# A change to a kernel

A Trainium2 kernel in Tile. Each change is traced through the code before it is run; then its result is given, and at the end why.

## The inputs

From the reference program:

~~~python
D_MODEL = 1024
BATCH = 1
SEQ = 2048
DEPTH = 1
SSM_WIDTH = D_MODEL // 2
SSM_GROUP = 16
SSM_GROUPS = SSM_WIDTH // SSM_GROUP
SSM_STATE = 64
ATTN_HEADS = 8
ATTN_HEAD_DIM = 64
ATTN_WIDTH = ATTN_HEADS * ATTN_HEAD_DIM
Q_BLOCK = 128
LN_EPS = 1e-5
DEEPNORM_ALPHA = (2.0 * DEPTH) ** 0.25
DEEPNORM_BETA = (8.0 * DEPTH) ** -0.25
IN_SPLITS = (SSM_WIDTH, SSM_WIDTH, ATTN_WIDTH, ATTN_WIDTH, ATTN_WIDTH, ATTN_HEADS,
             ATTN_WIDTH, D_MODEL, D_MODEL)
IN_COLS = sum(IN_SPLITS)
kernel_name = "hybrid_s5_fox_gated_deepnorm"
~~~

The reference program's inputs, by name, type and shape:

~~~text
x: float32 [1, 2048, 1024]
c: float32 [1, 1024]
w_ada: float32 [1, 1024, 3072]
b_ada: float32 [1, 3072]
w_in: float32 [1, 1024, 5128]
b_f: float32 [1, 8]
lam_re: float32 [1, 32, 64]
lam_im: float32 [1, 32, 64]
log_dt: float32 [1, 32]
ssm_b_re: float32 [1, 32, 64, 16]
ssm_b_im: float32 [1, 32, 64, 16]
ssm_c_re: float32 [1, 32, 16, 64]
ssm_c_im: float32 [1, 32, 16, 64]
ssm_d: float32 [1, 512]
w_glu: float32 [1, 512, 1024]
w_proj_ssm: float32 [1, 512, 1024]
w_proj_attn: float32 [1, 512, 1024]
w_out: float32 [1, 1024, 1024]
ln_g: float32 [1, 1024]
ln_b: float32 [1, 1024]
~~~

## The kernel

This version passes the check below. Parts that the changes do not touch are left out, as marked.

~~~python
from contextlib import ExitStack
import concourse.bass as bass
import concourse.tile as tile
from concourse import mybir
from concourse._compat import with_exitstack
from concourse.masks import make_identity
F32 = mybir.dt.float32
F32R = mybir.dt.float32r
I32 = mybir.dt.int32
AF = mybir.ActivationFunctionType
ALU = mybir.AluOpType
AX = mybir.AxisListType
PSUM = bass.MemoryType.PSUM
S = 2048
D = 1024
NW = 4
WT = 512
KD = D // 128
NG = 32
GH = 16
CL = 8
NCH = S // CL
CW = WT // CL
NH = 8
DH = 64
ALPHA = 2.0 ** 0.25
EPS = 1e-5
NEG = 1.0e30
PI_2 = 1.5707963267948966
PI_A = 1.5703125
PI_B = 4.837512969970703e-4
PI_C = 7.549790126404332e-8
PKN = 163
C_XS, C_ZS, C_Q, C_K, C_V, C_F, C_ZA, C_GS, C_GA = 0, 512, 1024, 1536, 2048, 2560, 2568, 3080, 4104
class Model:
    LAT = dict(pe=dict(dve=230, act=270, pool=260, pe=0), dve=dict(pe=190, act=150, pool=130, dve=125),
               act=dict(pe=190, dve=198, pool=110, act=0), pool=dict(pe=190, dve=155, act=175, pool=100))
    def lat(self, e, by):
        return self.LAT.get(e, {}).get(by, 70.0)
    def __init__(self):
        self.t = dict(pe=0.0, dve=0.0, act=0.0, pool=0.0, sp=0.0, dma=0.0)
        self.wr, self.ac = {}, {}
        self.slots, self.count = {}, {}
        self.held = []
    def tile(self, pool, shape, dtype, tag=None, bufs=1, name=None):
        if tag is None:
            return pool.tile(shape, dtype, name=name)
# ... lines 48 to 53 left out
        t = pool.tile(shape, dtype, tag=tag, bufs=bufs, name=name)
        self.slots[key] = t.tensor.name
        self.ac[t.tensor.name] = {"sp" if e == "in" else e: end for e, end in self.ac.get(old, {}).items()}
        return t
    @staticmethod
    def aps(kw):
        rd, wt = [], []
        for k, v in kw.items():
            if isinstance(v, bass.AP) and v.space != bass.MemoryType.DRAM:
                (wt if k in ("out", "accum_out") else rd).append(v.tensor.name)
        return rd, wt
# ... lines 65 to 105 left out
        by = n * o.shape[0] * 4
# ... lines 107 to 122 left out
    def settle(self, rd, wt, dma=False):
        for h in [h for h in self.held if any(n in h[2] for n in rd)
                  or any(n in h[1] or (not dma and n in h[2]) for n in wt)]:
            if h in self.held:
                self.release(h)
    def release(self, h):
        self.held.remove(h)
        h[3]()
    def flush(self, now):
        for h in [h for h in self.held if h[0] <= now]:
            if h in self.held:
                self.release(h)
    def merge(self, streams):
        live = [[g, 0.0] for g in streams]
        def pump(e):
            try:
                e[1] = next(e[0])
            except StopIteration:
                live.remove(e)
        while live:
            now = self.t["pe"]
            self.flush(now)
            best = None
            for e in live:
                r = e[1]() if callable(e[1]) else e[1]
                if r is None:
                    continue
                if r <= now + 1:
                    best = (r, e)
                    break
                if best is None or r < best[0]:
                    best = (r, e)
            assert best is not None, "no stream can go on"
            self.t["pe"] = max(now, best[0])
            pump(best[1])
        self.flush(float("inf"))
class Engine:
    def __init__(self, model, name, eng):
        self.m, self.name, self.eng = model, name, eng
    def __getattr__(self, op):
        fn = getattr(self.eng, op)
        def call(**kw):
            self.m.settle(*self.m.aps(kw), dma=self.name == "sp")
            self.m.run(self.name, op, kw)
            return fn(kw["out"], 0.0) if op == "memset" else fn(**kw)
        return call
    def when(self, **kw):
        d = self.m.deps(self.name, kw)
        return d if self.name in ("pe", "sp") else max(d, self.m.t[self.name])
    def soon(self, op, /, **kw):
        yield self.when(**kw)
        getattr(self, op)(**kw)
    def later(self, op, /, **kw):
        rd, wt = self.m.aps(kw)
        self.m.settle(rd, wt, dma=True)
        self.m.held.append((self.m.deps(self.name, kw), rd, wt, lambda: getattr(self, op)(**kw)))
@with_exitstack
def hybrid_layer(ctx: ExitStack, tc: tile.TileContext, x, c, w_ada, b_ada, w_in, b_f, lam_re, lam_im,
# ... lines 181 to 183 left out
    M = Model()
    T = M.tile
    pe, dve, act, pool, sp = (Engine(M, n, e) for n, e in (
        ("pe", nc.tensor), ("dve", nc.vector), ("act", nc.scalar), ("pool", nc.gpsimd), ("sp", nc.sync)))
    def scratch(name, shape):
        if scr is not None and name in scr:
            return scr[name]
        return nc.dram_tensor(name, shape, F32, kind="Internal").ap()
# ... lines 192 to 203 left out
    h_sc = scratch("h_sc", (512, S))
    ms_sc = scratch("ms_sc", (D, S))
    oz_sc = scratch("oz_sc", (512, S))
    def pl(es, name, bufs=1, **kw):
        return es.enter_context(tc.tile_pool(name=name, bufs=bufs, reuse_waits="tile", **kw))
    def pround(o, i):
        pool.tensor_scalar(out=o, in0=i, scalar1=1.0, scalar2=1.0, op0=ALU.mult, op1=ALU.mult)
    def f32(t):
        return t.bitcast(F32)
# ... lines 213 to 215 left out
    ident = const.tile([128, 128], F32, name="ident")
    maskb = const.tile([128, 128], F32, name="maskb")
    mods = const.tile([128, 24], F32, name="mods")
    cact = const.tile([128, KD], F32, name="cact")
    bt = const.tile([128, 24], F32, name="bt")
    psp = pl(ctx, "psp", space=PSUM)
# ... lines 222 to 228 left out
    fz = stg.tile([128, 16, 8], F32, name="fz")
    bfb = stg.tile([128, 8], F32, name="bfb")
    utp = pl(esl, "ut01")
    uh = [[utp.tile([128, WT], F32R, name=f"uh{w}_{k}") for k in range(KD)] for w in range(2)]
    ul = [[utp.tile([128, WT], F32R, name=f"ul{w}_{k}") for k in range(KD)] for w in range(2)]
# ... lines 234 to 237 left out
    def ps_tile(n=[0]):
        n[0] += 1
        tag, bufs = (("acc", 1) if n[0] % 4 == 0 else ("sc", 3))
        return T(psp, [128, 512], F32, tag=tag, bufs=bufs, name="pp")
    def pt_tile():
        return T(psp, [128, 512], F32, tag="pt", bufs=2, name="pt")
    def bg_tile():
        return T(psp, [128, 512], F32, tag="bg", bufs=2, name="bg")
    def load_wide(col, n):
        raw = T(wpa, [128, KD, 264], F32, tag="raw", bufs=1, name="raw")
        sp.later("dma_start", out=raw[:, :, 0:n], in_=w_in2[:, col:col + n].rearrange("(k p) n -> p k n", p=128))
        return raw
    def split_wide(raw, n):
        hi = T(wpa, [128, KD, 264], F32R, tag="hi", bufs=2, name="hi")
        lo = T(wpa, [128, KD, 264], F32R, tag="lo", bufs=2, name="lo")
        for k0 in range(0, KD, 2):
            s = (slice(None), slice(k0, k0 + 2), slice(0, n))
            act.activation(out=hi[s], in_=raw[s], func=AF.Copy)
            pool.tensor_sub(out=lo[s], in0=raw[s], in1=f32(hi[s]))
        return hi, lo
# ... lines 258 to 271 left out
    done = dict(ln=[0] * NW, mods=0, tr=0, lo=0, w=0)
    def until(f):
        return lambda: 0.0 if f() else None
    def modulation():
        cth = adp.tile([128, KD], F32, name="cth")
        act.activation(out=cth, in_=cact, func=AF.Tanh, scale=0.5)
        one = adp.tile([128, 1], F32, name="one")
# ... lines 279 to 283 left out
        def products(kt):
            wt = wts[kt]
            pr = T(adp, [128, 2, 256], F32, tag="pr", bufs=2, name="pr")
            for i in range(2):
                yield from act.soon("activation", out=pr[:, i], in_=wt[:, 6 + i], func=AF.Identity,
                                    scale=cact[:, 6 + i:7 + i])
            yield from pool.soon("tensor_add", out=pr[:, 0], in0=pr[:, 0], in1=pr[:, 1])
            prs.append(pr)
# ... lines 292 to 327 left out
    def column_sums(acc, n, c0):
        for g in range(n // 512):
            ps = ps_tile()
            yield pe.when(out=ps, in_=acc)
            for i in range(4):
                pe.transpose(out=ps[:, i * 128:(i + 1) * 128], in_=acc[:, (4 * g + i) * 128:(4 * g + i + 1) * 128],
                             identity=ident)
            o = mods[:, c0 + 4 * g:c0 + 4 * g + 4]
            dve.tensor_reduce(out=o, in_=ps.rearrange("p (a b) -> p a b", b=128), axis=AX.X, op=ALU.add)
        e = c0 + n // 128
        dve.tensor_add(out=mods[:, c0:e], in0=mods[:, c0:e], in1=bt[:, c0:e])
    def load_ada(kt):
        wt = T(adp, [128, KD, 256], F32, tag="wada", bufs=4, name="wada")
        for i in range(2):
            c0 = i * D + kt * 128
            sp.later("dma_start", out=wt[:, :, i * 128:(i + 1) * 128],
                     in_=w_ada[0][:, c0:c0 + 128].rearrange("(k p) n -> p k n", p=128))
        wts.append(wt)
    def load_w(kt):
        raw = T(adp, [128, 512], F32, tag="wk", bufs=4, name="wk")
        sp.later("dma_start", out=raw, in_=w_in2[kt * 128:(kt + 1) * 128, C_XS:C_XS + 512])
        wrows.append(raw)
    wts, wrows, xq, lo_q = [], [], [], []
    def load_x(i):
        if i in (6, 7):
            xt = adp.tile([128, D], F32, name=f"xt{i}")
        else:
            xt = T(lnp, [128, D], F32, tag="xt", bufs=6, name="xt")
        sp.later("dma_start", out=xt, in_=x2[i * 128:(i + 1) * 128, :])
        xq.append(xt)
# ... lines 358 to 377 left out
    def modulated():
        for w in range(NW):
            yield until(lambda: len(units) > w)
            xts = units[w]
            for kt in range(KD):
# ... lines 383 to 388 left out
                if w == 2 and kt == 0:
                    esad.close()
                    utq = pl(esl, "ut23")
                    for w_ in range(2, 4):
                        uh.append([utq.tile([128, WT], F32R, name=f"uh{w_}_{k}") for k in range(KD)])
                        ul.append([utq.tile([128, WT], F32R, name=f"ul{w_}_{k}") for k in range(KD)])
# ... lines 395 to 405 left out
    def low_parts():
        for n in range(32):
            yield until(lambda: lo_q)
            w, kt, ut = lo_q.pop(0)
            if w:
                yield from dve.soon("tensor_copy", out=uh[w][kt], in_=ut)
            yield from (pool if w == 0 or kt % 2 else dve).soon("tensor_sub", out=ul[w][kt], in0=ut, in1=f32(uh[w][kt]))
            done["ln"][w] = kt + 1
            done["lo"] = n + 1
# ... lines 415 to 494 left out
    def load_narrow(col):
        raw = T(wpb, [128, KD, 128], F32, tag="raw", bufs=2, name="raw")
        sp.later("dma_start", out=raw, in_=w_in2[:, col:col + 128].rearrange("(k p) n -> p k n", p=128))
        return raw
    def split_narrow(raw):
        hi = T(wpb, [128, KD, 128], F32R, tag="hi", bufs=2, name="hi")
        lo = T(wpb, [128, KD, 128], F32R, tag="lo", bufs=2, name="lo")
        for k0 in (0, 4):
            pround(hi[:, k0:k0 + 4], raw[:, k0:k0 + 4])
            pool.tensor_sub(out=lo[:, k0:k0 + 4], in0=raw[:, k0:k0 + 4], in1=f32(hi[:, k0:k0 + 4]))
        return hi, lo
    def projections():
        jobs = []
        for kind, col, n in (("k", C_K, 4), ("q", C_Q, 4), ("zs", C_ZS, 4), ("za", C_ZA, 4),
                             ("gs", C_GS, 8), ("ga", C_GA, 8)):
            for m in range(n):
                jobs.append((kind, m, col + 128 * m))
        raws = {2: load_narrow(jobs[2][2]), 3: load_narrow(jobs[3][2])}
        ws = {2: split_narrow(raws.pop(2))}
        for j, (kind, m, col) in enumerate(jobs):
            if 2 < j + 2 < len(jobs) and j + 2 not in raws and j + 2 > 3:
                raws[j + 2] = load_narrow(jobs[j + 2][2])
            if j < 2:
                (hi, lo), c0 = wk[0], 128 * j
            else:
                (hi, lo), c0 = ws.pop(j), 0
            for w in range(NW):
                ps = ps_tile()
                for kt in range(KD):
                    a, b = hi[:, kt, c0:c0 + 128], lo[:, kt, c0:c0 + 128]
                    yield pe.when(out=ps, a=a, b=b)
                    pe.matmul(out=ps, lhsT=a, rhs=uh[w][kt], start=(kt == 0), stop=False)
                    pe.matmul(out=ps, lhsT=a, rhs=ul[w][kt], start=False, stop=False)
                    pe.matmul(out=ps, lhsT=b, rhs=uh[w][kt], start=False, stop=(kt == KD - 1))
                if w == 0 and j + 1 in raws:
                    ws[j + 1] = split_narrow(raws.pop(j + 1))
                tk = slice(w * WT, (w + 1) * WT)
                if kind in "qk":
                    sc = 0.125 if kind == "q" else 1.0
                    dst = q_sc if kind == "q" else k_sc
                    st = T(stg, [128, 2, 512], F32, tag="st", bufs=2, name="st")
                    act.activation(out=st[:, 0].bitcast(F32R), in_=ps, func=AF.Copy, scale=sc)
                    dve.scalar_tensor_tensor(out=st[:, 1].bitcast(F32R), in0=ps, scalar=sc, in1=st[:, 0],
                                             op0=ALU.mult, op1=ALU.subtract)
                    sp.later("dma_start", out=dst[:, m * 128:(m + 1) * 128, tk].rearrange("a c t -> c a t"), in_=st)
                else:
                    st = T(stg, [128, 2, 512], F32, tag="st", bufs=2, name="st")
                    act.activation(out=st[:, 0], in_=ps, func=AF.Tanh, scale=0.5)
                    dst = {"za": za_sc, "zs": zs_sc, "gs": gs_sc, "ga": ga_sc}[kind]
                    if kind[0] == "z":
                        dve.scalar_tensor_tensor(out=st[:, 1], in0=st[:, 0], scalar=1.0, in1=ps, op0=ALU.add,
                                                 op1=ALU.mult)
                    sp.later("dma_start", out=dst[m * 128:(m + 1) * 128, tk], in_=st[:, int(kind[0] == "z")])
            if j == 1:
                M.flush(float("inf"))
                eswa.close()
                done["wide"] = True
        done["proj"] = True
    def forget_bias():
        with ExitStack() as es:
# ... lines 555 to 557 left out
            ab, e, s, s2, r = (fp.tile([128, n], F32, name=f"f{i}") for i in range(5))
# ... lines 559 to 572 left out
            one = fp.tile([8, 512], F32, name="fone")
            nc.vector.memset(one, 1.0)
            prev = None
            for w in range(NW):
# ... lines 577 to 580 left out
                row = fp.tile([8, 512], F32, name=f"frow{w}")
# ... lines 582 to 588 left out
    def gate():
        with ExitStack() as es:
            gp = pl(es, "gp", side="right")
            acc = gp.tile([128, D], F32, name="gacc")
# ... lines 593 to 605 left out
    def ssm_params():
        with ExitStack() as es:
            p0 = pl(es, "spp", side="right")
            pk = p0.tile([128, NG, PKN], F32, name="pk")
            uv = p0.tile([128, 4, NG], F32, name="uv")
# ... lines 611 to 613 left out
            def t32():
                n_t[0] += 1
                return p.tile([32, 64], F32, name=f"t32_{n_t[0]}")
            lr, li = t32(), t32()
            ldt = p.tile([32, 1], F32, name="ldt")
# ... lines 619 to 624 left out
            dve.tensor_scalar(out=arg, in0=li, scalar1=ldt, scalar2=None, op0=ALU.mult)
            def rnd(o, i, scale):
                dve.tensor_scalar(out=o, in0=i, scalar1=scale, scalar2=12582912.0, op0=ALU.mult, op1=ALU.add)
                dve.tensor_scalar(out=o, in0=o, scalar1=-12582912.0, scalar2=None, op0=ALU.add)
# ... lines 629 to 638 left out
            def horner(o, co):
                dve.tensor_scalar(out=o, in0=r2, scalar1=co[0], scalar2=co[1], op0=ALU.mult, op1=ALU.add)
                for k in co[2:]:
                    dve.tensor_mul(out=o, in0=o, in1=r2)
                    dve.tensor_scalar(out=o, in0=o, scalar1=k, scalar2=None, op0=ALU.add)
# ... lines 644 to 654 left out
            def lin(o, p0_, q0, p1, q1, sub):
                dve.tensor_mul(out=a, in0=p0_, in1=q0)
                dve.tensor_mul(out=b, in0=p1, in1=q1)
                (dve.tensor_sub if sub else dve.tensor_add)(out=o, in0=a, in1=b)
# ... lines 659 to 662 left out
            NP = 21
            Q = p.tile([32, NP, 128], F32, name="Qp")
# ... lines 665 to 688 left out
            def put(o, t, s_lo, s_hi):
                for hf, s in ((0, s_lo), (1, s_hi)):
                    dve.tensor_scalar(out=o[:, hf * 64:(hf + 1) * 64], in0=t, scalar1=s, scalar2=None, op0=ALU.mult)
# ... lines 692 to 700 left out
            Z = p.tile([32, 2, 128], F32, name="Zp")
# ... lines 702 to 718 left out
            with ExitStack() as es2:
                pb = pl(es2, "spb", side="right")
                bs = pb.tile([128, NG, GH], F32, name="bs")
                bw = pb.tile([128, NG, GH], F32, name="bw")
                t1 = pb.tile([128, NG, GH], F32, name="t1")
# ... lines 724 to 746 left out
            ta_ = [p0.tile([128, NG, 8], F32, name=f"ta{i}") for i in range(2)]
            u_ = [p0.tile([128, NG], F32, name=f"u{i}") for i in range(2)]
# ... lines 749 to 774 left out
    def side():
# ... lines 776 to 780 left out
        sq["dsk"] = p.tile([16, NG], F32, name="dsk")
        sp.dma_start(out=sq["dsk"], in_=ssm_d[0].rearrange("(g h) -> h g", h=GH))
        sq["kp"] = p.tile([16, 2, 240], F32, name="kp")
        nc.gpsimd.memset(sq["kp"], 0.0)
        sq["sign"] = p.tile([128, 1], F32, name="sgn")
# ... lines 786 to 792 left out
    def stage_l():
        yield until(lambda: sq["ready"])
        p = sq["p"]
        for g in range(NG):
            yield until(lambda: sq["c"] >= g - 3 and sq["x"] >= g - 1)
            pk = T(p, [128, PKN], F32, tag="pk", bufs=4, name="pkg")
            xr = T(p, [128, NCH], F32, tag="xr", bufs=2, name="xr")
            yield sp.when(out=pk, b=xr)
            sp.dma_start(out=pk, in_=pk_sc[g])
            sp.dma_start(out=xr, in_=x_sc[g * GH:(g + 1) * GH].rearrange("h j c -> (h j) c"))
            sq["st"][g] = dict(pk=pk, xr=xr)
    def stage_a():
        yield until(lambda: sq["ready"])
        p, sign = sq["p"], sq["sign"]
        for g in range(NG):
# ... lines 808 to 811 left out
            def bc(t, n):
                return t.unsqueeze(2).to_broadcast([128, n, GH])
            def bm(t, n):
                return t.unsqueeze(1).to_broadcast([128, n, GH])
            def gj(t):
                return t.unsqueeze(1).to_broadcast([128, GH, CL])
            def gh(t):
                return t.unsqueeze(2).to_broadcast([128, GH, CL])
            G = T(p, [128, GH, CL], F32, tag="G", bufs=1, name="G")
            t1 = T(p, [128, GH, CL], F32, tag="t1", bufs=1, name="t1")
            CA = T(p, [128, 9, GH], F32, tag="CA", bufs=1, name="CA")
# ... lines 823 to 889 left out
    def stage_t():
        for g in range(NG):
            yield until(lambda: g in sq["st"] and "tx" in sq["st"][g] and sq["d"] >= g - 1)
            p, d = sq["p"], sq["st"][g]
            TT = T(p, [128, 2, 128], F32R, tag="T", bufs=2, name="T")
            tx = d["tx"]
            yield from act.soon("activation", out=TT.rearrange("p a (h t) -> p a t h", h=GH),
                                in_=tx.rearrange("p a (t h) -> p a t h", h=GH), func=AF.Copy)
            d["t"] = (TT[:, 0, :], TT[:, 1, :])
            sq["t"] = g + 1
    def mm3(ps, a, b, start, stop):
        pe.matmul(out=ps, lhsT=a[0], rhs=b[0], start=start, stop=False)
        pe.matmul(out=ps, lhsT=a[0], rhs=b[1], start=False, stop=False)
        pe.matmul(out=ps, lhsT=a[1], rhs=b[0], start=False, stop=stop)
    def swap(o, i):
        yield act.when(out=o, in_=i)
        for a, b in ((0, 64), (64, 0)):
            act.activation(out=o[a:a + 64, :], in_=i[b:b + 64, :], func=AF.Copy)
    def stage_c():
        for g in range(NG):
# ... lines 910 to 912 left out
            U = ps[:, 0:NCH]
# ... lines 914 to 948 left out
    def stage_d():
        for g in range(NG):
# ... lines 951 to 953 left out
            Y = ps[:, 0:NCH]
# ... lines 955 to 967 left out
    at = dict(k={}, v={}, f={}, n=0, q={}, qr=0)
    rounds = [(h, p_) for h in range(NH) for p_ in range(8)]
    RING = 6
    def load_keys():
        h, j = divmod(at["n"], 4)
        at["n"] += 1
        ks = T(at["p"], [128, 512], F32R, tag="ks", bufs=RING, name="ks")
        vs = T(at["p"], [128, 4, 128], F32R, tag="vs", bufs=RING, name="vs")
        fb = T(at["p"], [128, 512], F32, tag="fb", bufs=RING, name="fb")
        tk = slice(j * 512, (j + 1) * 512)
        for a in range(2):
            sp.dma_start(out=f32(ks[a * 64:(a + 1) * 64]), in_=k_sc[a, h * 64:(h + 1) * 64, tk])
        sp.dma_start(out=fb, in_=f_sc[h:h + 1, tk].to_broadcast([128, 512]))
        sp.dma_start(out=f32(vs), in_=v_sc[h, tk, :].rearrange("(n p) e -> p n e", p=128))
        at["k"][h, j], at["v"][h, j], at["f"][h, j] = ks, vs, fb
    def load_q():
        r = at["qr"]
        at["qr"] += 1
        h, p_ = rounds[r]
        qd = T(at["p"], [128, 2, 256], F32R, tag="qd", bufs=3, name="qd")
        for hf in range(2):
            sp.dma_start(out=f32(qd[hf * 64:(hf + 1) * 64]),
                         in_=q_sc[:, h * 64:(h + 1) * 64, p_ * 256:(p_ + 1) * 256].rearrange("a d t -> d a t"))
        at["q"][r] = qd
    esat, esb = ExitStack(), ExitStack()
    def pools():
        nonlocal atp, bgp
        yield until(lambda: done.get("ssm"))
        if stop >= 2:
            at["p"] = pl(esat, "atin", side="right")
# ... lines 998 to 1000 left out
            load_keys()
        yield until(lambda: done.get("proj"))
        M.flush(float("inf"))
        eswb.close()
        esl.close()
        if stop < 2:
            return
        bgp = pl(esb, "bgp")
        atp = pl(esat, "atp", side="right")
        done["at"] = done["bg"] = True
    atp = bgp = None
    NCK = 24
    WR = 10
    ck = dict(tiles={}, jobs=0)
    def weight_chunks():
        order = [(w_glu, 4 + i // 2 if i % 2 == 0 else i // 2) for i in range(8)]
        order += [(w_proj_ssm, i) for i in range(8)] + [(w_proj_attn, i) for i in range(8)]
        yield until(lambda: done.get("bg"))
        raws = []
        def load():
            if order:
                src, i = order.pop(0)
                raw = T(bgp, [128, 4, 128], F32, tag="wraw", bufs=2, name="wraw")
                sp.later("dma_start", out=raw, in_=src[0][:, i * 128:(i + 1) * 128].rearrange("(k p) n -> p k n", p=128))
                raws.append(raw)
        load()
        for n in range(NCK):
            yield until(lambda: n < WR or n - WR in ck["free"])
            load()
            raw = raws.pop(0)
            hi = T(bgp, [128, 4, 128], F32R, tag="wh", bufs=WR, name="wh")
            lo = T(bgp, [128, 4, 128], F32R, tag="wl", bufs=WR, name="wl")
            yield from pool.soon("tensor_scalar", out=hi, in0=raw, scalar1=1.0, scalar2=1.0, op0=ALU.mult,
                                 op1=ALU.mult)
            yield from pool.soon("tensor_sub", out=lo, in0=raw, in1=f32(hi))
            ck["tiles"][n] = (hi, lo)
    ck["free"] = set()
    def mm4(ps, n, bh, bl, o=slice(None)):
        hi, lo = ck["tiles"][n]
        for kt in range(4):
            yield until(lambda: len(bl) > kt)
            yield pe.when(out=ps, a=hi, b=lo, c=bh[kt], d=bl[kt])
            pe.matmul(out=ps, lhsT=hi[:, kt, :], rhs=bh[kt][:, o], start=(kt == 0), stop=False)
            pe.matmul(out=ps, lhsT=hi[:, kt, :], rhs=bl[kt][:, o], start=False, stop=False)
            pe.matmul(out=ps, lhsT=lo[:, kt, :], rhs=bh[kt][:, o], start=False, stop=(kt == 3))
        ck["jobs"] += 1
    act_in = {}
    def inputs():
        yield until(lambda: done.get("bg"))
        order = [(kind, w, kt) for kind in (("y", "h", "o") if stop > 2 else ("y", "h")) for w in range(NW)
                 for kt in range(4)]
        raws = []
        def load():
            kind, w, kt = order.pop(0)
            rv = T(bgp, [128, WT], F32, tag="yr", bufs=2, name="yr")
            r = slice(kt * 128, (kt + 1) * 128)
            if kind == "y":
                rv = rv.rearrange("p (t c) -> p t c", t=CL)
                src = y_sc[r, :, w * CW:(w + 1) * CW]
            else:
                src = (h_sc if kind == "h" else oz_sc)[r, w * WT:(w + 1) * WT]
            sp.later("dma_start", out=rv, in_=src)
            raws.append((kind, w, kt, rv))
        def there():
            kind, w, kt = order[0]
            return kind == "y" or (kind == "h" and w < done.get("glu", 0)) or (kind == "o" and w < done.get("oz", 0))
        while order or raws:
            while order and len(raws) < 2 and there():
                load()
            if not raws:
                yield until(there)
                continue
            kind, w, kt, rv = raws.pop(0)
            if kt == 0:
                act_in[kind, w] = ([], [])
            hs, lq = act_in[kind, w]
            yield until(lambda: done.get("used", 0) >= len(act_in) - 2)
            hi = T(bgp, [128, WT], F32R, tag="bh", bufs=8, name="bh")
            lo = T(bgp, [128, WT], F32R, tag="bl", bufs=8, name="bl")
            hv, lv, fv = hi, lo, f32(hi)
            if kind == "y":
                hv, lv, fv = (t.rearrange("p (c t) -> p t c", t=CL) for t in (hi, lo, f32(hi)))
            if kind == "y" and w == 0:
                yield from act.soon("activation", out=hv, in_=rv, func=AF.Copy)
            else:
                yield from pool.soon("tensor_scalar", out=hv, in0=rv, scalar1=1.0, scalar2=1.0, op0=ALU.mult,
                                     op1=ALU.mult)
            yield from pool.soon("tensor_sub", out=lv, in0=rv, in1=fv)
            hs.append(hi)
            lq.append(lo)
    sides, side_q = [], []
    def load_side():
        kind, w, m = sides.pop(0)
        zt = T(bgp, [128, 512], F32, tag="zt", bufs=3, name="zt")
        r = slice(m * 128, (m + 1) * 128)
        if kind == "o":
            tk = slice(w * 256, (w + 1) * 256)
            sp.later("dma_start", out=zt[:, 0:256], in_=ga_sc[r, tk])
            sp.later("dma_start", out=zt[:, 256:512], in_=ms_sc[r, tk])
        else:
            sp.later("dma_start", out=zt, in_=(zs_sc if kind == "y" else gs_sc)[r, w * WT:(w + 1) * WT])
        side_q.append(zt)
    def next_side():
        while sides and len(side_q) < 2:
            if sides[0][0] == "o" and (done.get("used", 0) < 8 or stop < 3):
                break
            load_side()
        return side_q.pop(0)
    def background():
        sides.extend([("y", w, m) for w in range(NW) for m in range(4)] +
                     [("h", w, m) for w in range(NW) for m in range(8)] +
                     [("o", u, m) for u in range(8) for m in range(8)])
        for w in range(NW):
            yield until(lambda: ("y", w) in act_in)
            bh, bl = act_in["y", w]
            tk = slice(w * WT, (w + 1) * WT)
            for m in range(4):
                zt = next_side()
                pb, pa = bg_tile(), bg_tile()
                yield until(lambda: 2 * m + 1 in ck["tiles"])
                yield from mm4(pb, 2 * m, bh, bl)
                yield from mm4(pa, 2 * m + 1, bh, bl)
                if w == NW - 1:
                    ck["free"] |= {2 * m, 2 * m + 1}
                th = T(bgp, [128, 512], F32, tag="th", bufs=2, name="th")
                act.activation(out=th, in_=pb, func=AF.Tanh, scale=0.25)
                yield dve.when(out=th)
                dve.scalar_tensor_tensor(out=th, in0=th, scalar=1.0, in1=pa, op0=ALU.add, op1=ALU.mult)
                yield from pool.soon("tensor_mul", out=th, in0=th, in1=zt)
                sp.later("dma_start", out=h_sc[m * 128:(m + 1) * 128, tk], in_=th)
            done["used"] = done.get("used", 0) + 1
            M.flush(float("inf"))
            done["glu"] = w + 1
        for w in range(NW):
            yield until(lambda: ("h", w) in act_in)
            bh, bl = act_in["h", w]
            tk = slice(w * WT, (w + 1) * WT)
            for m in range(8):
                zt = next_side()
                ps = bg_tile()
                yield until(lambda: 8 + m in ck["tiles"])
                yield from mm4(ps, 8 + m, bh, bl)
                if w == NW - 1:
                    ck["free"].add(8 + m)
                yield dve.when(out=zt, in_=zt)
                dve.scalar_tensor_tensor(out=zt, in0=zt, scalar=1.0, in1=ps, op0=ALU.add, op1=ALU.mult)
                sp.later("dma_start", out=ms_sc[m * 128:(m + 1) * 128, tk], in_=zt)
            done["used"] += 1
            if w == NW - 1:
                M.flush(float("inf"))
        if stop < 3:
            return
        yield until(lambda: "fin" in done)
        fin = done["fin"]
        for u in range(8):
            w, o = u // 2, slice((u % 2) * 256, (u % 2) * 256 + 256)
            yield until(lambda: ("o", w) in act_in)
            bh, bl = act_in["o", w]
            mg[u] = []
            for m in range(8):
                zt = next_side()
                gt, mt = zt[:, 0:256], zt[:, 256:512]
                ps = bg_tile()
                yield until(lambda: 16 + m in ck["tiles"] and 8 * u + m - MR < done.get("mused", 0))
                yield from mm4(ps[:, 0:256], 16 + m, bh, bl, o)
                mh = T(fin, [128, 256], F32R, tag="mh", bufs=MR, name="mh")
                ml = T(fin, [128, 256], F32R, tag="ml", bufs=MR, name="ml")
                yield dve.when(out=gt, in_=gt)
                dve.scalar_tensor_tensor(out=gt, in0=gt, scalar=1.0, in1=ps[:, 0:256], op0=ALU.add, op1=ALU.mult)
                dve.tensor_add(out=mt, in0=mt, in1=gt)
                yield from act.soon("activation", out=mh, in_=mt, func=AF.Copy)
                yield from dve.soon("tensor_sub", out=ml, in0=mt, in1=f32(mh))
                mg[u].append((mh, ml))
            if u % 2:
                done["used"] += 1
    MR = 12
    AHEAD = 64
    EC = 512
    mg = {}
    box = {}
    exps = []
    def scores():
        fds = {}
        yield until(lambda: done.get("at"))
        def share(r):
            h, p_ = rounds[r]
            return AHEAD * (36 * h + p_ * (p_ + 1) / 2) / (36 * NH) - 3
        def diag(r):
            h, p_ = rounds[r]
            fd = T(atp, [128, 2, 128], F32, tag="fd", bufs=3, name="fd")
            o = (p_ % 2) * 256
            pool.tensor_add(out=fd, in0=at["f"][h, p_ // 2][:, o:o + 256].rearrange("p (b k) -> p b k", b=2),
                            in1=maskb.unsqueeze(1).to_broadcast([128, 2, 128]))
            fds[r] = fd
        for r, (h, p_) in enumerate(rounds):
            yield until(lambda: done.get("tt", 0) >= r - 2)
            yield until(lambda: ck["jobs"] >= share(r))
            if at["qr"] < min(r + 3, len(rounds)):
                load_q()
            if at["n"] < 4 * NH and at["n"] <= 4 * h + p_ // 2 + 2 and (at["n"] - RING) // 4 < (done.get("tt", 0)) // 8:
                load_keys()
            yield until(lambda: (h, p_ // 2) in at["k"] or keys_wait(r))
            if r not in fds:
                diag(r)
            qd = at["q"].pop(r)
            srow = T(atp, [128, 2, S], F32, tag="srow", bufs=3, name="srow")
            mx = T(atp, [128, 2, 5], F32, tag="mx", bufs=3, name="mx")
# ... lines 1208 to 1213 left out
            for qb in range(2):
                i = 2 * p_ + qb
                slot = 0
                for b in range(nb):
# ... lines 1218 to 1227 left out
                    for c0, c1, bias in ((0, off, fb[:, 0:max(off, 1)]), (off, off + 128, fds[r][:, qb, :])):
                        if c1 > c0 and c1 <= 512:
                            dve.tensor_tensor_reduce(out=srow[:, qb, 512 * b + c0:512 * b + c1], in0=ps[:, c0:c1],
                                                     in1=bias, scale=1.0, scalar=-3.0e38, op0=ALU.subtract,
                                                     op1=ALU.max, accum_out=mx[:, qb, slot:slot + 1])
                            slot += 1
                dve.tensor_reduce(out=nm[:, qb:qb + 1], in_=mx[:, qb, 0:slot], axis=AX.X, op=ALU.max, negate=True)
                exps.append((r, qb, i, srow, nm, ls, li, lb))
                if qb == 0 and r + 1 < len(rounds) and (rounds[r + 1][0], rounds[r + 1][1] // 2) in at["f"]:
                    diag(r + 1)
            done["qk"] = r + 1
    def keys_wait(r):
        if (at["n"] - RING) // 4 < done.get("tt", 0) // 8 or at["n"] < RING:
            load_keys()
        return rounds[r][0] * 4 + rounds[r][1] // 2 < at["n"]
    def exponentials():
        while True:
            yield lambda: 0.0 if exps or done.get("qk", 0) == len(rounds) else None
            if not exps:
                return
            r, qb, i, srow, nm, ls, li, lb = exps.pop(0)
            n = 128 * (i + 1)
            for j, c0 in enumerate(range(0, n, EC)):
# ... lines 1251 to 1262 left out
    def weights_times_v():
        for r, (h, p_) in enumerate(rounds):
            yield until(lambda: r in box)
            srow, lb = box.pop(r)
            za = T(atp, [64, 256], F32, tag="za", bufs=2, name="za")
            sp.dma_start(out=za, in_=za_sc[h * 64:(h + 1) * 64, p_ * 256:(p_ + 1) * 256])
            nt = p_ + 1
            pend, t, acc, first = [], 0, None, True
            pt = None
            while t < nt or pend:
                rt = rp = None
                if t < nt and len(pend) < 3:
                    if pt is None:
                        pt = pt_tile()
                    rt = pe.when(out=pt, in_=srow)
                if pend:
                    if acc is None:
                        acc = T(psp, [128, 512], F32, tag="acc", bufs=1, name="acc")
                    rp = pe.when(out=acc, a=pend[0][1], b=pend[0][2], c=lb)
                r_ = min(v for v in (rt, rp) if v is not None)
                yield r_
                if rp is None or (rt is not None and rt <= rp):
                    last = t == nt - 1
                    ph = T(atp, [128, 512], F32R, tag="ph", bufs=3, name="ph")
# ... lines 1287 to 1304 left out
                else:
                    t_, ph, plo = pend.pop(0)
                    if first:
                        for qb in range(2):
# ... lines 1309 to 1311 left out
                    for kt in range(2):
                        v = at["v"][h, t_ // 2][:, 2 * (t_ % 2) + kt, :]
                        c = slice((kt ^ (t_ == nt - 1)) * 256, (kt ^ (t_ == nt - 1)) * 256 + 256)
                        pe.matmul(out=acc[:, 0:256], lhsT=v, rhs=ph[:, c], start=(t_ == 0 and kt == 0), stop=False)
                        pe.matmul(out=acc[:, 0:256], lhsT=v, rhs=plo[:, c], start=False,
# ... lines 1317 to 1319 left out
            ol = T(atp, [64, 256], F32, tag="ot", bufs=2, name="ot")
            act.activation(out=o, in_=acc[0:64, :], func=AF.Copy)
            act.activation(out=ol, in_=acc[64:128, 0:256], func=AF.Copy)
            fins.append((r, o, ol, za))
        yield until(lambda: done.get("fins", 0) == len(rounds))
        M.flush(float("inf"))
        esat.close()
        done["at"] = None
    fins = []
    def normalize():
        while done.get("fins", 0) < len(rounds):
            yield until(lambda: fins)
            r, o, ol, za = fins.pop(0)
            h, p_ = rounds[r]
            v = o[:, 0:256]
            yield from pool.soon("tensor_add", out=v, in0=v, in1=ol)
            yield from pool.soon("tensor_mul", out=v, in0=v, in1=o[:, 256:512])
            yield from pool.soon("tensor_mul", out=v, in0=v, in1=za)
            sp.later("dma_start", out=oz_sc[h * 64:(h + 1) * 64, p_ * 256:(p_ + 1) * 256], in_=v)
            if h == NH - 1 and p_ % 2:
                M.flush(float("inf"))
                done["oz"] = p_ // 2 + 1
            done["fins"] = r + 1
    def output():
        yield until(lambda: done.get("at", 0) is None)
        fin = pl(ctx_r, "fin")
        done["fin"] = fin
        wo = [[fin.tile([128, KD, 512], F32R, name=f"wo{a}{i}") for i in range(2)] for a in "hl"]
        rows = [fin.tile([128, D], F32, name=n) for n in ("gtb", "lgb", "lbb")]
        raws = []
        def load(n):
            raw = T(fin, [128, 512], F32, tag="wor", bufs=2, name="wor")
            sp.later("dma_start", out=raw, in_=w_out[0][(n % KD) * 128:(n % KD + 1) * 128,
                                                       (n // KD) * 512:(n // KD + 1) * 512])
            raws.append(raw)
        load(0)
        for i in range(2):
            for k in range(KD):
                if i * KD + k + 1 < 2 * KD:
                    load(i * KD + k + 1)
                raw = raws.pop(0)
                yield from act.soon("activation", out=wo[0][i][:, k], in_=raw, func=AF.Copy)
                yield from dve.soon("tensor_sub", out=wo[1][i][:, k], in0=raw, in1=f32(wo[0][i][:, k]))
        for t, src in zip(rows, (gt_sc, ln_g, ln_b)):
            sp.dma_start(out=t, in_=src.to_broadcast([128, D]))
        gtb, lgb, lbb = rows
        done["rows"] = lgb, lbb
        for u in range(8):
            for i in range(2):
                t0 = u * 256 + i * 128
                xt = T(fin, [128, D], F32, tag="xt", bufs=1, name="xt3")
                rt = T(fin, [128, D], F32, tag="rt", bufs=2, name="rt3")
                sp.later("dma_start", out=xt, in_=x2[t0:t0 + 128, :])
                o = slice(i * 128, (i + 1) * 128)
                for hf in range(2):
                    cs = slice(hf * 512, (hf + 1) * 512)
                    ps = T(psp, [128, 512], F32, tag="sc", bufs=3, name="po")
                    for kt in range(KD):
                        yield until(lambda: u in mg and len(mg[u]) > kt)
                        mh, ml = mg[u][kt]
                        yield pe.when(out=ps, a=mh, b=ml, c=wo[0][hf], d=wo[1][hf])
                        pe.matmul(out=ps, lhsT=mh[:, o], rhs=wo[0][hf][:, kt, :], start=(kt == 0), stop=False)
                        pe.matmul(out=ps, lhsT=mh[:, o], rhs=wo[1][hf][:, kt, :], start=False, stop=False)
                        pe.matmul(out=ps, lhsT=ml[:, o], rhs=wo[0][hf][:, kt, :], start=False, stop=(kt == KD - 1))
                        if i and hf:
                            done["mused"] = done.get("mused", 0) + 1
                    dve.tensor_mul(out=rt[:, cs], in0=ps, in1=gtb[:, cs])
                    dve.scalar_tensor_tensor(out=rt[:, cs], in0=xt[:, cs], scalar=ALPHA, in1=rt[:, cs],
                                             op0=ALU.mult, op1=ALU.add)
                tails.append((t0, rt))
    tails = []
    ctx_r = ExitStack()
    def tail():
        for n in range(16):
            yield until(lambda: tails)
            t0, rt = tails.pop(0)
            fin = done["fin"]
            st = T(fin, [128, 2, 6], F32, tag="st3", bufs=2, name="st3")
            mv = T(fin, [128, 1, 2], F32, tag="mv3", bufs=2, name="mv3")
            for hf in range(2):
                yield from dve.soon("bn_stats", out=st[:, hf, :], in_=rt[:, hf * 512:(hf + 1) * 512])
            dve.bn_aggr(out=mv[:, 0, :], in_=st)
            rs, nm = yield from rstd_of(fin, mv, 1)
            lgb, lbb = done["rows"]
            for hf in range(2):
                c = slice(hf * 512, (hf + 1) * 512)
                yield from dve.soon("scalar_tensor_tensor", out=rt[:, c], in0=rt[:, c], scalar=mv[:, 0, 0:1],
                                    in1=lgb[:, c], op0=ALU.subtract, op1=ALU.mult)
                yield from dve.soon("scalar_tensor_tensor", out=rt[:, c], in0=rt[:, c], scalar=rs, in1=lbb[:, c],
                                    op0=ALU.mult, op1=ALU.add)
                sp.later("dma_start", out=out[0, t0:t0 + 128, c], in_=rt[:, c])
    streams = [side(), stage_d(), stage_r(), stage_c(), stage_t(), stage_b(), stage_a(), stage_l(), pools()]
    if stop >= 2:
        streams += [exponentials(), weights_times_v(), normalize(), scores()]
    if stop >= 3:
        streams += [tail()]
    if stop >= 2:
        streams += [inputs(), weight_chunks(), background()]
    if stop >= 3:
        streams += [output()]
    M.merge(streams + [projections()])
    ctx_r.close()
    esb.close()
_INS = ['x', 'c', 'w_ada', 'b_ada', 'w_in', 'b_f', 'lam_re', 'lam_im', 'log_dt', 'ssm_b_re', 'ssm_b_im',
        'ssm_c_re', 'ssm_c_im', 'ssm_d', 'w_glu', 'w_proj_ssm', 'w_proj_attn', 'w_out', 'ln_g', 'ln_b']
_OUTS = [((1, S, D), 'float32')]
def kernel(**inputs):
    import numpy as _np
    import concourse.bacc as _bacc
    import concourse.tile as _tile
    from concourse import mybir as _mybir
    from concourse.bass_utils import run_bass_kernel_spmd as _run
    nc = _bacc.Bacc("TRN2", target_bir_lowering=False, num_devices=1)
    arrays, args = {}, []
    for name in _INS:
        a = _np.ascontiguousarray(inputs[name])
        arrays[f"in_{name}_dram"] = a
        args.append(nc.dram_tensor(f"in_{name}_dram", a.shape, _mybir.dt.from_np(a.dtype), kind="ExternalInput").ap())
    for i, (shape, dtype) in enumerate(_OUTS):
        dt = _mybir.dt.from_np(_np.dtype(dtype))
        args.append(nc.dram_tensor(f"out_{i}_dram", shape, dt, kind="ExternalOutput").ap())
    with _tile.TileContext(nc) as tc:
# ... lines 1442 to 1445 left out
~~~

## The check

Each version is built for the chip and then run in the instruction-level simulator with its race detector on. The run must end, and the outputs must be finite and agree with the reference within bounds. A version can fail by a data race, a semaphore race, a deadlock, NaN or inf, wrong values, a read of memory that it has not written, or a refusal by the build. The simulator fills memory that was never written with NaN and refuses most reads of bytes that still belong to an earlier tile. Tile gives a tile its slot at its first write; tiles of one tag take their slots in the order in which the code first writes them, while other ready work may be reordered; a deadlock over slots is found when the kernel is built. The race detector takes semaphore waits and drains, with what follows from them, as order. Queue order serves between TensorE's matmuls and transposes, except in the row-tile case below; on another engine it does not order a compute instruction's write after an earlier compute instruction's read, whatever the distance. It also counts as data races, when nothing orders them, two engines on one PSUM bank and 32-partition quadrant, reads included; two matmuls from different row tiles of one tiling mode into one bank and quadrant; and two Pool instructions in which different Q7 cores both read or both write the same 16 partitions, the cores being counted from each operand's start partition. A wait on an engine's compute instruction covers its earlier compute instructions. Most reads of SBUF or PSUM bytes last written under another tensor's name are refused, padding included.

## Change 1, to the kernel above

~~~diff
--- before.py
+++ after.py
@@ -1091,6 +1091,7 @@
     sides, side_q = [], []
     def load_side():
         kind, w, m = sides.pop(0)
+        live["zt"] += 1
         zt = T(bgp, [128, 512], F32, tag="zt", bufs=3, name="zt")
         r = slice(m * 128, (m + 1) * 128)
         if kind == "o":
@@ -1101,78 +1102,98 @@
             sp.later("dma_start", out=zt, in_=(zs_sc if kind == "y" else gs_sc)[r, w * WT:(w + 1) * WT])
         side_q.append(zt)
     def next_side():
-        while sides and len(side_q) < 2:
+        while sides and live["zt"] < 3 and len(side_q) < 2:
             if sides[0][0] == "o" and (done.get("used", 0) < 8 or stop < 3):
                 break
             load_side()
         return side_q.pop(0)
+    posts = []
+    live = dict(bg=0, zt=0)
+    def finish():
+        while not done.get("posts"):
+            yield until(lambda: posts or done.get("posts"))
+            if posts:
+                yield from posts.pop(0)
     def background():
         sides.extend([("y", w, m) for w in range(NW) for m in range(4)] +
                      [("h", w, m) for w in range(NW) for m in range(8)] +
                      [("o", u, m) for u in range(8) for m in range(8)])
+        def gated(w, m, pa, pb, zt):
+            th = T(bgp, [128, 512], F32, tag="th", bufs=2, name="th")
+            yield from act.soon("activation", out=th, in_=pb, func=AF.Tanh, scale=0.25)
+            yield from dve.soon("scalar_tensor_tensor", out=th, in0=th, scalar=1.0, in1=pa, op0=ALU.add, op1=ALU.mult)
+            live["bg"] -= 2
+            yield from pool.soon("tensor_mul", out=th, in0=th, in1=zt)
+            live["zt"] -= 1
+            sp.later("dma_start", out=h_sc[m * 128:(m + 1) * 128, w * WT:(w + 1) * WT], in_=th)
+            if m == 3:
+                M.flush(float("inf"))
+                done["glu"] = w + 1
+        def ssm_part(w, m, ps, zt):
+            yield from dve.soon("scalar_tensor_tensor", out=zt, in0=zt, scalar=1.0, in1=ps, op0=ALU.add, op1=ALU.mult)
+            live["bg"] -= 1
+            live["zt"] -= 1
+            sp.later("dma_start", out=ms_sc[m * 128:(m + 1) * 128, w * WT:(w + 1) * WT], in_=zt)
+        def merged(u, ps, zt):
+            gt, mt = zt[:, 0:256], zt[:, 256:512]
+            mh = T(done["fin"], [128, 256], F32R, tag="mh", bufs=MR, name="mh")
+            ml = T(done["fin"], [128, 256], F32R, tag="ml", bufs=MR, name="ml")
+            yield from dve.soon("scalar_tensor_tensor", out=gt, in0=gt, scalar=1.0, in1=ps[:, 0:256], op0=ALU.add,
+                                op1=ALU.mult)
+            live["bg"] -= 1
+            yield from dve.soon("tensor_add", out=mt, in0=mt, in1=gt)
+            yield from act.soon("activation", out=mh, in_=mt, func=AF.Copy)
+            yield from dve.soon("tensor_sub", out=ml, in0=mt, in1=f32(mh))
+            live["zt"] -= 1
+            mg[u].append((mh, ml))
         for w in range(NW):
             yield until(lambda: ("y", w) in act_in)
             bh, bl = act_in["y", w]
-            tk = slice(w * WT, (w + 1) * WT)
             for m in range(4):
+                yield until(lambda: live["bg"] == 0 and (side_q or live["zt"] < 3))
                 zt = next_side()
+                live["bg"] += 2
                 pb, pa = bg_tile(), bg_tile()
                 yield until(lambda: 2 * m + 1 in ck["tiles"])
                 yield from mm4(pb, 2 * m, bh, bl)
                 yield from mm4(pa, 2 * m + 1, bh, bl)
                 if w == NW - 1:
                     ck["free"] |= {2 * m, 2 * m + 1}
-                th = T(bgp, [128, 512], F32, tag="th", bufs=2, name="th")
-                act.activation(out=th, in_=pb, func=AF.Tanh, scale=0.25)
-                yield dve.when(out=th)
-                dve.scalar_tensor_tensor(out=th, in0=th, scalar=1.0, in1=pa, op0=ALU.add, op1=ALU.mult)
-                yield from pool.soon("tensor_mul", out=th, in0=th, in1=zt)
-                sp.later("dma_start", out=h_sc[m * 128:(m + 1) * 128, tk], in_=th)
+                posts.append(gated(w, m, pa, pb, zt))
             done["used"] = done.get("used", 0) + 1
-            M.flush(float("inf"))
-            done["glu"] = w + 1
         for w in range(NW):
             yield until(lambda: ("h", w) in act_in)
             bh, bl = act_in["h", w]
-            tk = slice(w * WT, (w + 1) * WT)
             for m in range(8):
+                yield until(lambda: live["bg"] < 2 and (side_q or live["zt"] < 3))
                 zt = next_side()
+                live["bg"] += 1
                 ps = bg_tile()
                 yield until(lambda: 8 + m in ck["tiles"])
                 yield from mm4(ps, 8 + m, bh, bl)
                 if w == NW - 1:
                     ck["free"].add(8 + m)
-                yield dve.when(out=zt, in_=zt)
-                dve.scalar_tensor_tensor(out=zt, in0=zt, scalar=1.0, in1=ps, op0=ALU.add, op1=ALU.mult)
-                sp.later("dma_start", out=ms_sc[m * 128:(m + 1) * 128, tk], in_=zt)
+                posts.append(ssm_part(w, m, ps, zt))
             done["used"] += 1
-            if w == NW - 1:
-                M.flush(float("inf"))
-        if stop < 3:
-            return
-        yield until(lambda: "fin" in done)
-        fin = done["fin"]
-        for u in range(8):
+        for u in range(8 if stop >= 3 else 0):
+            yield until(lambda: "fin" in done)
             w, o = u // 2, slice((u % 2) * 256, (u % 2) * 256 + 256)
             yield until(lambda: ("o", w) in act_in)
             bh, bl = act_in["o", w]
             mg[u] = []
             for m in range(8):
+                yield until(lambda: live["bg"] < 2 and (side_q or live["zt"] < 3)
+                            and 8 * u + m - MR < done.get("mused", 0))
                 zt = next_side()
-                gt, mt = zt[:, 0:256], zt[:, 256:512]
+                live["bg"] += 1
                 ps = bg_tile()
-                yield until(lambda: 16 + m in ck["tiles"] and 8 * u + m - MR < done.get("mused", 0))
+                yield until(lambda: 16 + m in ck["tiles"])
                 yield from mm4(ps[:, 0:256], 16 + m, bh, bl, o)
-                mh = T(fin, [128, 256], F32R, tag="mh", bufs=MR, name="mh")
-                ml = T(fin, [128, 256], F32R, tag="ml", bufs=MR, name="ml")
-                yield dve.when(out=gt, in_=gt)
-                dve.scalar_tensor_tensor(out=gt, in0=gt, scalar=1.0, in1=ps[:, 0:256], op0=ALU.add, op1=ALU.mult)
-                dve.tensor_add(out=mt, in0=mt, in1=gt)
-                yield from act.soon("activation", out=mh, in_=mt, func=AF.Copy)
-                yield from dve.soon("tensor_sub", out=ml, in0=mt, in1=f32(mh))
-                mg[u].append((mh, ml))
+                posts.append(merged(u, ps, zt))
             if u % 2:
                 done["used"] += 1
+        yield until(lambda: live["bg"] == 0)
+        done["posts"] = True
     MR = 12
     AHEAD = 64
     EC = 512
@@ -1414,7 +1435,7 @@
     if stop >= 3:
         streams += [tail()]
     if stop >= 2:
-        streams += [inputs(), weight_chunks(), background()]
+        streams += [finish(), inputs(), weight_chunks(), background()]
     if stop >= 3:
         streams += [output()]
     M.merge(streams + [projections()])
~~~

### Trace

1. The hunks, in order.
- `load_side`: adds `live["zt"] += 1` per `zt` tile (tag `zt`, bufs=3).
- `next_side`: adds the bound `live["zt"] < 3`.
- New `posts`, `live`, and a stream `finish()` that runs queued generators one at a time.
- `background`: the vector, scalar and Pool work after the matmuls moves into `gated`, `ssm_part` and `merged`. It touches tags `th` (2), `zt` (3), `bg` (PSUM, 2), `mh`/`ml` (12), and DRAM `h_sc`, `ms_sc`.
- The y, h and o loops gain `until` gates. `done["glu"]` moves into `gated`. The flush after the last h window goes. The o loop folds in the `stop` test, and `done["posts"]` ends `finish`.
- `streams`: `finish()` enters before `inputs()`.

2. Names. `load_side` uses `live` before the line `live = dict(bg=0, zt=0)`, but only when called from `background`, which `M.merge` starts later. The `live` inside `Model.merge` is a local of another function. `gated` takes w, m, pa, pb and zt as arguments, so a later loop trip cannot change them. Closed by `posts.append(gated(w, m, pa, pb, zt))`.

3. PSUM slots in the y loop. Could a third `bg` tile be taken while a reader of the first is not yet written in the code?
- Trip m=0: `live["bg"] == 0`, then += 2, `pb` and `pa` are taken, 24 matmuls are issued, and the post is queued.
- Trip m=1 waits for `live["bg"] == 0`.
- In `gated`, the activation reads `pb`, then the `scalar_tensor_tensor` reads `pa`, and only then comes `live["bg"] -= 2`. Both readers are emitted before the next matmul into those slots.
- Tile orders the matmul behind them, so bank sharing between TensorE and the other engines is also covered. The Trainium skill's PSUM page says such overlap on one bank and quadrant is a collision.

4. PSUM slots in the h and o loops. The gate is `live["bg"] < 2`, one tile per trip.
- Entering h after the last y, bg=2 until the post's vector op is emitted, so h trip 0 waits.
- Middle: bg=1 with post k queued, so trip k+1 takes the second slot. Trip k+2 waits until post k has emitted its vector read. Posts run first in, first out, so slot k is the one that frees.
- From h to o the count carries over the same way. It closes at the decrement following each `dve.soon`.

5. The `zt` ring. Start: zt=0, `next_side` loads tiles 0 and 1 and pops 0, leaving zt=2. Trip 1 loads 2 (zt=3) and pops 1. Tile 3 needs zt<3, so tile 0's post must have passed its decrement.
- `gated`: the decrement follows the Pool multiply, the last reader of `zt`.
- `merged`: it follows the final `tensor_sub`.
- `ssm_part`: it precedes `sp.later(... in_=zt)`. Is the store lost if a load slips between? No `yield` separates the two lines, so the store enters `M.held` before any other stream runs.

6. That held store against the next load into its slot. Whether `Model.tile` releases held users of the old tile lies in left-out lines 48 to 53. On the printed lines, the store is appended to `held` first. The load is also a `later`, and its tile inherits the old tile's access ends. If both are held and due, `flush` walks the list in order, store first. The gap between the two is shorter than in the old loop, so some doubt stays; nothing printed puts the load first.

7. Reads before loads. `zt` is filled by a held DMA. Each consumer is called through `Engine`, whose `settle` releases any held entry that writes a name being read: `any(n in h[2] for n in rd)`. In `merged`, both half loads name the same tensor and are released at the first op. The data is therefore written under that name before the read.

8. Empty queue. Can `side_q.pop(0)` fail? The gate asks `side_q or live["zt"] < 3`.
- With an empty queue and zt<3, `next_side` loads unless the head is "o" with `used` < 8. The head is "o" on an empty queue only in the o loop, where `used` is already 8 (four y plus four h).
- Loads total 16+32+64=112, and pops are the same 112.
- If zt=3 and the queue is empty, all three belong to posts, and `finish` lowers the count. No hang here.

9. `h_sc` order. `inputs` loads kind "h" only when `w < done.get("glu", 0)`. `gated` at m=3 queues its store, calls `M.flush(float("inf"))`, then sets `glu`. Posts of m=0..2 ran earlier and are flushed too. The writes therefore precede the reads in code order, and Tile orders the DMAs.

10. The removed flush for `ms_sc`. `used` reaches 8 when the w=3, m=7 post is merely queued. Can an "o" load read an unissued store?
- u=0 reads columns 0:256, written by w=0, 24 h trips or more before. u=6 is the first to read window 3, after 48 o trips.
- Posts are first in, first out, and o trip 2 needs bg<2, so all h posts have issued by then.
- `merge` flushes due stores on every turn. The h trips hold 12 matmuls each and a store is due at its vector op's end, so window 0's stores are long released by u=0, and window 3's by u=6.
- No load reaches a row not yet stored, given the side prefetch of two.

11. `th`. One post runs at a time, so first writes follow the tile order. The reuse of slot n by n+2 comes after a whole intervening job, as close as the old loop placed it.

12. `bh`/`bl` reuse. `done["used"]` is raised once the window's matmuls are issued, and they alone read those tiles.

13. `mh`/`ml`. The gate `8 * u + m - MR < done.get("mused", 0)` stands before the matmuls. Tile 12 (u=1, m=4) needs mused ≥ 1, so its predecessor in the slot has been read by `output` in its last pass. `mused` only grows, so taking the tile later inside `merged` stays valid. `mg[u] = []` precedes every append, and `output` waits on `len(mg[u]) > kt`. Waiting for u=0's eight entries needs no tile beyond 12, so no cycle forms.

14. Termination. After the last o trip, background waits for bg=0. The last post may still be inside `yield from`; `finish` completes it before re-testing `done["posts"]`. `merge` then ends with a full flush. `scores` needs `ck["jobs"]` up to 64*280/288-3 ≈ 59.2, against 64 jobs from y and h, and these depend only on timed yields in `finish`.

15. Operands. Every moved instruction keeps its engine, operands and memory. The Pool multiply reads only SBUF tiles, which matters because the Trainium skill's PSUM page bars GpSimd from PSUM. No tile is added.

16. Weighing. No certain fault was found. The riskiest access is the new `zt` load close behind the held `ms_sc` store of the same slot; with no yield between the decrement and `sp.later`, the store enters `held` first. A slot deadlock is the leftover possibility. The forecast is a pass.

Verdict before the run: it passes the check (chance of passing: 83 in 100).

### Result

The version passed the check.

## Why change 1 passed

A near version deadlocked:

~~~text
DeadlockException: Deadlock detected!
Tile bg_10573 (needed by I-10576, InstMatmult from kernel.py::167) is waiting for a slot of tag 'bg' (without tag= or offset=, a tile's tag is its name) of pool 'psp' (bufs=2); all of that tag's slots are held by bg_10360, bg_10361.
Tile qd_10688 (needed by I-10689, InstDMACopy from kernel.py::167) is waiting for a slot of tag 'qd' (without tag= or offset=, a tile's tag is its name) of pool 'atin' (bufs=3); all of that tag's slots are held by qd_10190, qd_10322, qd_10526.
If the tiles on a line above must be live at the same time, raise bufs= for their tag or give some of them another tag.
  line 1450, in kernel: with _tile.TileContext(nc) as tc:
~~~

From that version to this one (the hunks that bear on the fault; 3 others are left out):

~~~diff
--- before.py
+++ after.py
@@ -1108,4 +1109,5 @@
         return side_q.pop(0)
     posts = []
+    live = dict(bg=0, zt=0)
     def finish():
         while not done.get("posts"):
@@ -1121,5 +1123,7 @@
             yield from act.soon("activation", out=th, in_=pb, func=AF.Tanh, scale=0.25)
             yield from dve.soon("scalar_tensor_tensor", out=th, in0=th, scalar=1.0, in1=pa, op0=ALU.add, op1=ALU.mult)
+            live["bg"] -= 2
             yield from pool.soon("tensor_mul", out=th, in0=th, in1=zt)
+            live["zt"] -= 1
             sp.later("dma_start", out=h_sc[m * 128:(m + 1) * 128, w * WT:(w + 1) * WT], in_=th)
             if m == 3:
@@ -1128,4 +1132,6 @@
         def ssm_part(w, m, ps, zt):
             yield from dve.soon("scalar_tensor_tensor", out=zt, in0=zt, scalar=1.0, in1=ps, op0=ALU.add, op1=ALU.mult)
+            live["bg"] -= 1
+            live["zt"] -= 1
             sp.later("dma_start", out=ms_sc[m * 128:(m + 1) * 128, w * WT:(w + 1) * WT], in_=zt)
         def merged(u, ps, zt):
@@ -1135,7 +1141,9 @@
             yield from dve.soon("scalar_tensor_tensor", out=gt, in0=gt, scalar=1.0, in1=ps[:, 0:256], op0=ALU.add,
                                 op1=ALU.mult)
+            live["bg"] -= 1
             yield from dve.soon("tensor_add", out=mt, in0=mt, in1=gt)
             yield from act.soon("activation", out=mh, in_=mt, func=AF.Copy)
             yield from dve.soon("tensor_sub", out=ml, in0=mt, in1=f32(mh))
+            live["zt"] -= 1
             mg[u].append((mh, ml))
         for w in range(NW):
@@ -1143,6 +1151,7 @@
             bh, bl = act_in["y", w]
             for m in range(4):
-                yield until(lambda: not posts)
+                yield until(lambda: live["bg"] == 0 and (side_q or live["zt"] < 3))
                 zt = next_side()
+                live["bg"] += 2
                 pb, pa = bg_tile(), bg_tile()
                 yield until(lambda: 2 * m + 1 in ck["tiles"])
@@ -1157,6 +1166,7 @@
             bh, bl = act_in["h", w]
             for m in range(8):
-                yield until(lambda: not posts)
+                yield until(lambda: live["bg"] < 2 and (side_q or live["zt"] < 3))
                 zt = next_side()
+                live["bg"] += 1
                 ps = bg_tile()
                 yield until(lambda: 8 + m in ck["tiles"])
@@ -1173,6 +1183,8 @@
             mg[u] = []
             for m in range(8):
-                yield until(lambda: not posts and 8 * u + m - MR < done.get("mused", 0))
+                yield until(lambda: live["bg"] < 2 and (side_q or live["zt"] < 3)
+                            and 8 * u + m - MR < done.get("mused", 0))
                 zt = next_side()
+                live["bg"] += 1
                 ps = bg_tile()
                 yield until(lambda: 16 + m in ck["tiles"])
~~~

Moving the readers into `finish()` makes it easy to write a matmul into a third `bg` tile before the readers of the first two are written. The near version gated each job with `until(lambda: not posts)`. But `yield from posts.pop(0)` empties the list when a post starts, while `gated` can still be waiting inside `act.soon` or `dve.soon`. `background` could then take new tiles.

Its run shows the result. The matmul needing `bg_10573` finds both slots held by `bg_10360` and `bg_10361`, likely one `pb, pa` pair, since those are taken side by side. Likely their releasing readers sit behind work that needs TensorE, stopped at this matmul; the message does not name those readers. `qd_10688` waits too, likely because later score matmuls are stuck.

This version counts tiles. `live["bg"] -= 2` comes only after the `scalar_tensor_tensor` that reads `pa`, itself after the activation that reads `pb`. The y loop waits for `live["bg"] == 0`; the h and o loops wait for `live["bg"] < 2`. So at most two tiles are without a written reader. Before the change, the readers stood inline in `background` ahead of the next matmuls.

On a chip. No chip run of this version is shown, and a pass in the simulator leaves that open.

The trace in hindsight. Steps 3 and 4 decided it: both `bg` readers are emitted before the counter drops, so the near version's deadlock cannot arise here.

Step 14 is false in "these depend only on timed yields in `finish`": the 64 jobs also wait for `act_in` and `ck["tiles"]`, as `until(lambda: 2 * m + 1 in ck["tiles"])` shows. Its 59.2 and 64 recount correctly.

Step 12 is false in "they alone read those tiles": `inputs` also reads each `hi` tile in its Pool `tensor_sub`, through `in1=fv`. That read is emitted before `hs.append(hi)`, so before the window's matmuls that read that tile, and the step's conclusion stands.

Step 16 named the `zt` load as riskiest, while the near run broke on `bg`. Step 6 rested on left-out lines of `tile` and `deps`. Step 10 rested partly on the model's timing, whose `run` is left out. The pass settles for the checker the open doubts over the `zt` slot, the `ms_sc` flush and a leftover slot deadlock.

To carry over. When readers of a slot-limited tile move to a queue drained by another stream, check that the producer's gate opens only after the last reader is emitted; an empty queue may only mean that the work has been popped.
